# A change to a kernel

A Trainium2 kernel in raw Bass. Each change is traced through the code before it is run; then its result is given, and at the end why.

## The inputs

From the reference program:

~~~python
D_MODEL = 1024
BATCH = 1
SEQ = 256
DEPTH = 1
DEC_BATCH = 1
DEC_SEQ = 64
PAST_LEN = 128
CHUNK = 64
SSM_HEADS = 16
SSM_HEAD_DIM = 64
D_SSM = SSM_HEADS * SSM_HEAD_DIM
SSM_GROUPS = 2
D_STATE = 128
CONV_W = 4
D_CONV = D_SSM + 2 * SSM_GROUPS * D_STATE
SSD_CHUNK = CHUNK
ATT_HEADS = 8
ATT_HEAD_DIM = 64
D_ATT = ATT_HEADS * ATT_HEAD_DIM
LEFT_CHUNKS = 8
ATT_LEFT = LEFT_CHUNKS * CHUNK
BAND = ATT_LEFT + CHUNK
REL_CLIP = 128
ATT_SCALE = ATT_HEAD_DIM ** -0.5
D_MIX = D_SSM + D_ATT
D_IN_PROJ = D_SSM + D_CONV + SSM_HEADS + 3 * D_ATT
N_EXPERTS = 32
TOP_K = 4
D_FF = D_MODEL
SWIGLU_ALPHA = 1.702
SWIGLU_LIMIT = 7.0
MOE_BLOCK = 128
EPS = 1e-5
kernel_name = "hybrid_ssd_chunkattn_moe_stream_step"
_drawn_inputs = setup_inputs
def setup_inputs(seed: int = 0) -> dict:
    key = jax.random.key(seed)
    ks = jax.random.split(key, 25)
    f32 = jnp.float32
    nrm = lambda k, shape, s: jax.random.normal(k, shape, f32) * s
    att_rows = min(ATT_LEFT, PAST_LEN)
    dt0 = jnp.exp(jax.random.uniform(ks[10], (DEPTH, SSM_HEADS), f32, math.log(1e-3), math.log(1e-1)))
    return {
        'x_prompt': nrm(ks[0], (BATCH, SEQ, D_MODEL), 1.0),
        'x_sample': nrm(ks[1], (DEC_BATCH, DEC_SEQ, D_MODEL), 1.0),
        'cache_k': nrm(ks[2], (DEPTH, DEC_BATCH, att_rows, ATT_HEADS, ATT_HEAD_DIM), 1.0),
        'cache_v': nrm(ks[3], (DEPTH, DEC_BATCH, att_rows, ATT_HEADS, ATT_HEAD_DIM), 1.0),
        'state_conv': nrm(ks[4], (DEPTH, DEC_BATCH, CONV_W - 1, D_CONV), 1.0),
        'state_ssm': nrm(ks[5], (DEPTH, DEC_BATCH, SSM_HEADS, SSM_HEAD_DIM, D_STATE), 0.1),
        'norm_mix_g': 1.0 + nrm(ks[6], (DEPTH, D_MODEL), 0.02),
        'w_in': nrm(ks[7], (DEPTH, D_MODEL, D_IN_PROJ), D_MODEL ** -0.5),
        'conv_w': nrm(ks[8], (DEPTH, CONV_W, D_CONV), CONV_W ** -0.5),
        'conv_b': nrm(ks[9], (DEPTH, D_CONV), 0.02),
        'dt_bias': dt0 + jnp.log(-jnp.expm1(-dt0)),
        'a_log': jnp.log(jax.random.uniform(ks[11], (DEPTH, SSM_HEADS), f32, 1.0, 16.0)),
        'd_skip': 1.0 + nrm(ks[12], (DEPTH, SSM_HEADS), 0.1),
        'ssm_norm_g': 1.0 + nrm(ks[13], (DEPTH, D_SSM), 0.02),
        'att_norm_g': 1.0 + nrm(ks[14], (DEPTH, D_ATT), 0.02),
        'rel_bias_table': nrm(ks[15], (DEPTH, ATT_HEADS, 2 * REL_CLIP + 1), 0.1),
        'w_out': nrm(ks[16], (DEPTH, D_MIX, D_MODEL), D_MIX ** -0.5),
        'norm_ffn_g': 1.0 + nrm(ks[17], (DEPTH, D_MODEL), 0.02),
        'w_router': nrm(ks[18], (DEPTH, D_MODEL, N_EXPERTS), D_MODEL ** -0.5),
        'b_router': nrm(ks[19], (DEPTH, N_EXPERTS), 0.01),
        'w_gate_up': nrm(ks[20], (DEPTH, N_EXPERTS, D_MODEL, 2 * D_FF), D_MODEL ** -0.5),
        'b_gate_up': nrm(ks[21], (DEPTH, N_EXPERTS, 2 * D_FF), 0.02),
        'w_down': nrm(ks[22], (DEPTH, N_EXPERTS, D_FF, D_MODEL), D_FF ** -0.5),
        'b_down': nrm(ks[23], (DEPTH, N_EXPERTS, D_MODEL), 0.02),
        'norm_final_g': 1.0 + nrm(ks[24], (D_MODEL,), 0.02),
    }
def setup_inputs(seed=0):
    import zlib
    import numpy as np
    out = dict(_drawn_inputs(seed))
    spreads = {}
    factors = {'b_gate_up': 6.84, 'b_down': 7.736, 'norm_final_g': 2.837}
    for name, (base, spread) in spreads.items():
        noise = np.random.default_rng([zlib.crc32(name.encode()), seed]).standard_normal(out[name].shape)
        drawn = base * np.exp(spread * noise) if base else spread * noise
        out[name] = jnp.asarray(drawn.astype(out[name].dtype))
    for name, factor in factors.items():
        out[name] = (out[name] * factor).astype(out[name].dtype)
    return out
~~~

## The kernel

This version passes the check below. Parts that the changes do not touch are left out, as marked.

~~~python
import numpy as np
import concourse.bass as bass
from concourse import mybir
from contextlib import ExitStack
D = 1024
SP, SS = 256, 64
HEADS, P_HEAD, NSTATE, GROUPS = 16, 64, 128, 2
D_SSM = HEADS * P_HEAD
D_CONV = D_SSM + 2 * GROUPS * NSTATE
TAPS = 4
AH, AD = 8, 64
D_ATT = AH * AD
# ... lines 13 to 16 left out
NE, TOPK, F = 32, 4, 1024
# ... lines 18 to 20 left out
ROWS = [128, 128, 64]
NT = 3
# ... lines 23 to 26 left out
KD = D // 128
# ... lines 28 to 43 left out
KEYS = ([128], [128, 128], [PAST, SS])
# ... lines 45 to 48 left out
def build(nc, x_prompt, x_sample, cache_k, cache_v, state_conv, state_ssm,
# ... lines 50 to 58 left out
    X = mybir.AxisListType.X
    ctx = ExitStack()
    with ctx:
        def sb(name, shape, dt=f32):
            return ctx.enter_context(nc.sbuf_tensor(name, shape, dt))
# ... lines 64 to 71 left out
        r6 = sb("r6", [128, 4096])
        lg = sb("lg", [128, NT, NE])
        expo = sb("expo", [128, NT, NE])
        chosen = sb("chosen", [128, NT, NE])
        pg = sb("pg", [128, NE, 2 * NT])
        pcur = sb("pcur", [128, NT])
        gprev = sb("gprev", [128, NT])
        nbk = sb("nbk", [128, 4, NE])
        bej = sb("bej", [128, 2])
        before = sb("before", [1, NE], i32)
        blocks = sb("blocks", [1, 1], i32)
        expert_of = sb("expert_of", [1, 128], i32)
        place_of = sb("place_of", [1, 128], i32)
        with ExitStack() as early:
            def sb_early(name, shape):
                return early.enter_context(nc.sbuf_tensor(name, shape, f32))
# ... lines 88 to 94 stand in the diff
        spare = sb("spare", [128, 928])
        b_gu3 = sb("b_gu3", [128, 2 * D], bf16)
        yy2 = sb("yy2", [128, 2, HALF], f32r)
        def view(region, at, *dims):
            n = int(np.prod(dims))
            v = region[:, at:at + n]
            if len(dims) == 2:
                return v.rearrange("p (a b) -> p a b", b=dims[1])
            if len(dims) == 3:
                return v.rearrange("p (a b c) -> p a b c", b=dims[1], c=dims[2])
            return v
        x = view(r1, 0, NT, D)
        z = view(r1, 0, NT, D)
        hT = view(r2, 0, KD, HC)
        kt = view(r2, 0, NT, D_ATT)
        late_slot = ring[:, SLOTS - 1, :]
        s_raw = late_slot[:, 0:1024].rearrange("p (c n) -> p c n", n=NSTATE)
        cso = late_slot[:, 1024:1024 + D_CONV]
        mixS = late_slot[:, 0:8 * TC].rearrange("p (k n) -> p k n", n=TC)
        mixA = late_slot[:, 8 * TC:12 * TC].rearrange("p (k n) -> p k n", n=TC)
        s_out = (late_slot[:, 2560:3584].rearrange("p (c n) -> p c n", n=NSTATE), view(r2, 1536, 8, NSTATE))
        pad = view(r3, 0, CT, HC + 3)
        xs = view(r3, 0, NT, D)
        bt = view(r3, 3072, NT, 256)
        xn = view(r3, 0, NT, D)
        ot = xn[:, :, 0:D_ATT]
# ... lines 121 to 123 left out
        eq = r4[:, 0:NT * TOPK * NE].rearrange("p (t k e) -> p t k e", k=TOPK, e=NE)
# ... lines 125 to 140 left out
        scratch = view(r6, 3072, D)
        dau = view(r6, 0, 8, 128)
        ee2 = (view(r6, 1024, 8, 128), view(e3, 0, 8, 128))
        xdt2 = (view(r6, 2048, 8, P_HEAD), view(e3, 1024, 8, P_HEAD))
        xw2 = (view(r6, 2560, 8, P_HEAD), view(e3, 1536, 8, P_HEAD))
        yo = view(r6, 3072, 8, P_HEAD)
        gm = view(r6, 3584, GROUPS, 128)
        hfT = (view(r6, 0, KD, 128), view(r6, 1024, KD, 128), view(r6, 2048, KD, SS))
        squares = view(r2, 0, D)
        xe = view(r6, 0, HALF)
        xt = view(r6, 512, 4, 2, CAP)
        ug = view(r6, 1024, HALF)
        sg = view(r6, 1536, HALF)
        uu = view(r6, 2048, HALF)
        ac = view(r6, 2560, HALF)
        at = view(r6, 3072, 4, 2, CAP)
# ... lines 157 to 162 stand in the diff
        xrest = view(r2, 1536, D)
        gfin = view(r2, 512, D)
        lgp = (view(r2, 1024, 128), view(r2, 1152, 128), view(r2, 1280, SS))
        chosen01 = view(r2, 1408, NE)
        ident = sb("ident", [128, 128])
        identb = sb("identb", [128, 128], bf16)
        stack = sb("stack", [128, NE])
        row_of = sb("row_of", [128, NE])
        upper = sb("upper", [128, 128])
        lower = sb("lower", [128, 128])
        ones = sb("ones", [128, 128])
        iota = sb("iota", [128, TC + 1])
        rank = iota[:, 1:TC + 1]
        prevT = sb("prevT", [128, CT, 3])
        cst = sb("cst", [128, CT, 6])
# ... lines 178 to 199 left out
        ps4 = sb("ps4", [128, NT])
        pidx = sb("pidx", [128, 1])
        PS = ctx.enter_context(nc.psum_tensor("PS", [128, 8, 512], f32))
        table_d = nc.dram_tensor("bias_table_clipped", (AH, 383), f32)
        names = """consts gain_in head_in late_in eps_ready par_mm par_ready cvhist_in ext_out bias_in sraw_in gfin_in ssq xnorm
            hT_mm hT_ready hist_mm hist_ev ck_mm ck_ready sraw_mm sraw_ev proj_mm proj_ev conv_done silu_done dt_mm t2_mm t2_dve
            dtc_ready ln_done cst_ready cst_mm cso_ready cso_out ktv_out lane_mm lane_ev dau_ready seg_mm seg_exp gt_mm
            gm_ready ed_ready m_ready xw_ready y_mm y_ev yb_free hst_mm hst_ev sout_out sqrt2 rec2 mixn turn_mm mixS_ready
            qk_mm mx_ready exp_ready pT_mm pT_ready pv_mm o_ready sqrt5 att_mm mixA_ready out_mm out_ev
            sqrt3 rstd_ready xn_ready hf_mm hf_dve hf_act lgp_mm pl_ready lgt_mm chosen_ready chosen01_ready rexp pv_ready pos_mm route_ready p_ready xe_mm ct_mm xe_ev
            xt_mm xt_ev gu_mm gate_mm gs_used gs_used1 gs_used2 ds_used g_ready sig_ready glu_ready up_ready act_ready
            comb_mm o_ev c_ready at_mm at_ev d_mm yy_ready bej_ready bej_mm b_hi brow_ready yyl_ready sel_ready rows_in up_in
            gates_ready gates_mm hi_ready mid_ready rest_ready xb_ready pcur_ready gates_held sqrt4 fin_ready y_out
# ... lines 213 to 218 left out
        def bank(b, rows=128):
# ... lines 220 to 229 left out
        def _(sp):
# ... lines 231 to 245 left out
            sp.dma_start(x[0:SS, 2, :], x_sample[0, :, :]).then_inc(x_in[2], 16)
# ... lines 247 to 281 left out
            for t in range(2):
                sp.wait_ge(s["fin_ready"], t + 1)
                sp.dma_start(y_prompt[0, 128 * t:128 * t + 128, :], xn[:, t, :]).then_inc(s["y_out"], 16)
            sp.wait_ge(s["fin_ready"], 3)
            sp.dma_start(y_sample[0, :, :], xn[0:SS, 2, :]).then_inc(s["y_out"], 16)
            sp.wait_ge(s["y_out"], 48)
            sp.wait_ge(s["ktv_out"], 6 * 16)
# ... lines 289 to 291 left out
        def _(pool):
            g = nc.gpsimd
            npc = [0]
            def step(ins):
                npc[0] += 1
                ins.then_inc(s["pchain"], 1)
                pool.wait_ge(s["pchain"], npc[0])
            for m in (upper, lower, ident, ones):
                step(g.memset(m[:, :], 0.0 if m is ident else 1.0))
            step(g.affine_select(out=ident[:, :], in_=ident[:, :], compare_op=ALU.not_equal, fill=1.0,
                                 base=0, pattern=[[-1, 128]], channel_multiplier=1))
            step(g.affine_select(out=upper[:, :], in_=upper[:, :], compare_op=ALU.is_ge, fill=0.0,
                                 base=0, pattern=[[1, 128]], channel_multiplier=-1))
            step(g.affine_select(out=lower[:, :], in_=lower[:, :], compare_op=ALU.is_gt, fill=0.0,
                                 base=0, pattern=[[-1, 128]], channel_multiplier=1))
            step(g.iota(iota_i, pattern=[[1, TC + 1]], base=0, channel_multiplier=0))
            step(g.tensor_copy(iota[:, :], iota_i))
            step(g.iota(pidx_i, pattern=[[0, 1]], base=0, channel_multiplier=1))
            step(g.tensor_copy(pidx[:, :], pidx_i))
            step(g.tensor_copy(identb[:, :], ident[:, :]))
# ... lines 312 to 317 stand in the diff
            def late(dst, src):
                pool.dma_start(dst, src).then_inc(s["late_in"], 16)
            late(ck[:, :], cache_k[0, 0].rearrange("n h d -> n (h d)"))
            late(cv[:, :], cache_v[0, 0].rearrange("n h d -> n (h d)"))
            late(wr[:, :, :], w_router[0].rearrange("(k p) n -> p k n", p=128))
            late(brt[:, :], b_router[0:1, :].to_broadcast([128, NE]))
            pool.dma_start(s_raw, state_ssm[0, 0].rearrange("(c a) p n -> (a p) c n", a=2)).then_inc(s["sraw_in"], 16)
# ... lines 325 to 331 stand in the diff
                else:
                    pool.wait_ge(s["hst_ev"], 2)
                pool.dma_start(dst[0, 0].rearrange("(c a) p n -> (a p) c n", a=2), s_out[n]).then_inc(s["sout_out"], 16)
            def residual(t):
                pool.wait_ge(s["sqrt2"], t + 1)
                if t < 2:
                    pool.wait_ge(s["lane_mm"], LANE_MIX[t])
                else:
                    pool.wait_ge(s["turn_mm"], 1)
                src = x_prompt[0, 128 * t:128 * t + 128, :] if t < 2 else x_sample[0, :, :]
                pool.dma_start(x[0:ROWS[t], t, :], src).then_inc(xres_in[t], 16)
            def bias_rows(m, arrived):
                for part in PART_ROWS:
                    pool.dma_start(b_gu[part:part + NE, m, :], b_gate_up[0][:, D * m:D * m + D]).then_inc(arrived, 16)
            residual(0)
            state_out(0, ssm_prompt)
# ... lines 348 to 350 left out
            for t in range(NT):
# ... lines 352 to 354 left out
                pool.dma_start(kd.rearrange("n h d -> n (h d)"), kt[0:rows, t, :]).then_inc(s["ktv_out"], 16)
                pool.dma_start(vd.rearrange("n h d -> n (h d)"), vt[0:rows, t, :]).then_inc(s["ktv_out"], 16)
            state_out(1, ssm_sample)
            pool.wait_ge(s["y_ev"], 6)
            bias_rows(1, s["up_in"])
            for c in range(4):
                pool.dma_start(b_dn[32 * c:32 * c + 32], b_down[0][:, 512 * (c // 2):512 * (c // 2) + 512])\
                    .then_inc(s["up_in"], 16)
            residual(2)
            pool.wait_ge(s["sout_out"], 2 * 16)
            for m in range(2):
                raw, parts = b_gu[:, m, :], b_gu3[:, D * m:D * m + D]
                pool.wait_ge(s["b_hi"], 2 * m + 1)
                step(g.memset(parts[NE:2 * NE], 0.0))
                for low in PART_ROWS[1:]:
                    step(g.tensor_tensor(raw[low:128], raw[low:128], parts[low:128], ALU.subtract))
                    last = g.tensor_copy(parts[low:128], raw[low:128])
                    if low < PART_ROWS[-1]:
                        step(last)
                last.then_inc(s["brow_ready"], 1)
                pool.wait_ge(s["brow_ready"], m + 1)
            for t in (1, 2):
# ... lines 377 to 386 stand in the diff
        @block.scalar
        def _(act):
            a = nc.scalar
            ac_n = [0]
            def step(ins):
                ac_n[0] += 1
                ins.then_inc(s["achain"], 1)
                act.wait_ge(s["achain"], ac_n[0])
            def gain(dst, src):
                act.dma_start(dst, src).then_inc(s["gain_in"], 16)
            def head(dst, src):
                act.dma_start(dst, src).then_inc(s["head_in"], 16)
            for at0, src in ((0, norm_mix_g[0]), (8, norm_ffn_g[0]), (16, ssm_norm_g[0]), (24, att_norm_g[0]), (28, conv_b[0])):
                k = src.shape[0] // 128
                gain(praw[at0:at0 + k, :], src.rearrange("(k p) -> k p", p=128))
            gain(praw[40:88, :], conv_w[0].rearrange("j (k p) -> (j k) p", p=128))
# ... lines 403 to 406 left out
            for t in range(NT):
# ... lines 408 to 410 left out
                a.activation(stat[0:rows, 3 + t:4 + t], stat[0:rows, t:t + 1], ACT.Sqrt,
                             scale=1.0 / D, bias=stat[0:rows, 10:11]).then_inc(s["ssq"], 1)
# ... lines 413 to 420 left out
            def copy_rows(dst, t, cols, b, func=ACT.Copy):
                if t < 2:
                    return a.activation(dst[:, t, cols], PS[:, b, :], func)
                for q in range(2):
                    last = a.activation(dst[0:SS, t, cols.start + 256 * q:cols.start + 256 * q + 256],
                                        PS[64 * q:64 * q + 64, b, 0:256], func)
                return last
            for c in range(CT):
                act.wait_ge(s["proj_mm"], c + 1)
                a.activation(pad[:, c, 3:3 + HC], PS[:, c % 4, 0:HC], ACT.Copy).then_inc(s["proj_ev"], 1)
# ... lines 431 to 438 left out
            for h in range(2):
                for t in range(NT):
                    n = CT + NT * h + t
                    act.wait_ge(s["proj_mm"], n + 1)
                    copy_rows(z, t, slice(512 * h, 512 * h + 512), n % 4, ACT.Silu).then_inc(s["proj_ev"], 1)
# ... lines 444 to 448 left out
            def feature_out(c):
                a.activation(qk[:, c, :], PS[:, lane(), 0:HC], ACT.Copy).then_inc(s["lane_ev"], 1)
            def values_out(t):
                copy_rows(vt, t, slice(0, 512), lane()).then_inc(s["lane_ev"], 1)
            def keys_out(t):
                a.activation(kt[0:ROWS[t], t, :], PS[0:ROWS[t], lane(), :], ACT.Copy).then_inc(s["lane_ev"], 1)
# ... lines 455 to 462 left out
            def state_rows(n, q, b):
                return a.activation(s_out[n][:, 4 * q:4 * q + 4, :], bank(b).rearrange("p (k n) -> p k n", k=4), ACT.Copy)
# ... lines 465 to 474 left out
                a.activation(ee2[i % 2][0:rows, :, 0:rows], seg_ps(PS, rows), ACT.Exp).then_inc(s["seg_exp"], 1)
# ... lines 476 to 495 left out
            def exponents(i):
                t, rows = i // 2, ROWS[i // 2]
                nk = (128, 256, PAST + SS)[t]
# ... lines 499 to 540 left out
            for q in range(2):
                a.activation(z[0:SS, 2, 512 * q:512 * q + 512], z[0:SS, 2, 512 * q:512 * q + 512], ACT.Identity,
                             scale=stat[0:SS, 18 + q:19 + q]).then_inc(s["mixn"], 1)
# ... lines 544 to 550 left out
            a.activation(b_gu3[:, 0:D], b_gu[:, 0, :], ACT.Copy).then_inc(s["b_hi"], 1)
            exponents(2)
            act.wait_ge(s["up_in"], 7 * 16)
            a.activation(yy2[:, 0, :], b_dn, ACT.Copy).then_inc(s["b_hi"], 1)
            a.activation(b_gu3[:, D:2 * D], b_gu[:, 1, :], ACT.Copy).then_inc(s["b_hi"], 1)
            norm_att(0)
            exponents(3)
            act.wait_ge(s["sout_out"], 16)
            attended_out(0)
            exponents(4)
            norm_att(1)
            attended_out(1)
            exponents(5)
            act.wait_ge(s["ktv_out"], 6 * 16)
            def mean_square(t):
                rows = ROWS[t]
                act.wait_ge(s["out_ev"], (12, 14, OUT_PARTS)[t])
                step(a.activation(squares[0:rows], x[0:rows, t, :], ACT.Square, accum_out=stat[0:rows, t:t + 1]))
                a.activation(stat[0:rows, 3 + t:4 + t], stat[0:rows, t:t + 1], ACT.Sqrt,
# ... lines 570 to 579 stand in the diff
                a.activation(xn[0:rows, t, :], x[0:rows, t, :], ACT.Identity, scale=stat[0:rows, 6 + t:7 + t])\
                    .then_inc(s["xn_ready"], 1)
            def half_turned(t):
                rows = ROWS[t]
                act.wait_ge(s["hf_mm"], 2 * t + 2)
                a.activation(hfT[t][:, 4:8, :], PS[:, hf_banks(t)[1], :].rearrange("p (k n) -> p k n", k=4)[:, :, 0:rows],
                             ACT.Copy).then_inc(s["hf_act"], 1)
            mean_square(0)
            half_turned(0)
            norm_att(2)
            high_parts(0)
            middle_parts(0)
            mean_square(1)
            half_turned(1)
            normalised_rows(1)
            mean_square(2)
# ... lines 596 to 605 left out
            a.activation(xe, bank(3), ACT.Copy).then_inc(s["xe_ev"], 1)
            act.wait_ge(s["gates_mm"], 1)
            a.activation(place[:, 0:TC], PS[:, 4, 0:TC], ACT.Copy).then_inc(s["c_ready"], 1)
            act.wait_ge(s["route_ready"], 1)
            total = act.value_load(blocks[0:1, 0:1], min_val=NE, max_val=MAX_BLOCKS)
            with act.Fori(0, total) as b:
# ... lines 612 to 615 left out
                a.activation(place[:, :], PS[:, 5, 0:128 * NT], ACT.Copy).then_inc(s["c_ready"], 1)
                act.wait_ge(s["xe_mm"], b + 2)
                a.activation(xe, bank(3), ACT.Copy).then_inc(s["xe_ev"], 1)
                act.wait_ge(s["at_mm"], b + 1)
                a.activation(at.rearrange("p a b c -> p (a b c)"), bank(4), ACT.Copy).then_inc(s["at_ev"], 1)
                act.wait_ge(s["d_mm"], b + 1)
                a.activation(yy2[:, 0, :], bank(2), ACT.Copy).then_inc(s["yy_ready"], 1)
            for t in range(NT):
                act.wait_ge(s["o_ev"], 6 * total + 2 * t + 4)
                step(a.activation(r6[0:ROWS[t], 0:D], x[0:ROWS[t], t, :], ACT.Square,
                                  accum_out=stat[0:ROWS[t], t:t + 1]))
                a.activation(stat[0:ROWS[t], 3 + t:4 + t], stat[0:ROWS[t], t:t + 1], ACT.Sqrt,
                             scale=1.0 / D, bias=stat[0:ROWS[t], 10:11]).then_inc(s["sqrt4"], 1)
        @block.vector
        def _(dve):
            v = nc.vector
            vc = [0]
            def step(ins):
                vc[0] += 1
                ins.then_inc(s["vchain"], 1)
                dve.wait_ge(s["vchain"], vc[0])
# ... lines 637 to 663 left out
            for c in range(CT):
                dve.wait_ge(s["proj_ev"], c + 1)
                step(v.tensor_copy(pad[:, c, 259:262], prevT[:, c, :]))
                step(v.tensor_scalar(conv[:, c, :], pad[:, c, 0:HC], cw[:, c, 0:1], cb[:, c:c + 1], ALU.mult, ALU.add))
                for j in range(1, TAPS):
                    ins = v.scalar_tensor_tensor(conv[:, c, :], pad[:, c, j:j + HC], cw[:, c, j:j + 1],
                                                 conv[:, c, :], ALU.mult, ALU.add)
# ... lines 671 to 683 left out
            for t in range(NT):
                step(v.tensor_tensor(dA[0:ROWS[t], t, :], PS[0:ROWS[t], 4, 16 * t:16 * t + 16],
                                     dtb[0:ROWS[t], :], ALU.add))
# ... lines 687 to 695 left out
            step(v.tensor_tensor(dt[:, :, :], dA[:, :, :], dtt[:, :, :], ALU.add))
# ... lines 697 to 709 left out
            def segments(i):
                t, gg, rows = i // 2, i % 2, ROWS[i // 2]
                v.tensor_tensor(dau[0:rows, :, 0:rows], bc(dA[0:rows, t, 8 * gg:8 * gg + 8].unsqueeze(2), rows, 8, rows),
                                bc(upper[0:rows, 0:rows].unsqueeze(1), rows, 8, rows), ALU.mult)\
                    .then_inc(s["dau_ready"], 1)
            def operands(i):
                t, gg, rows = i // 2, i % 2, ROWS[i // 2]
                hs = slice(8 * gg, 8 * gg + 8)
                xdt, xw, ee = xdt2[i % 2], xw2[i % 2], ee2[i % 2]
                if gg == 0:
                    dve.wait_ge(s["ed_ready"], t + 1)
                    ins = v.tensor_tensor(gm[0:rows, :, 0:rows],
                                          PS[0:rows, 0, 64:320].rearrange("p (g n) -> p g n", g=2)[:, :, 0:rows],
                                          bc(upper[0:rows, 0:rows].unsqueeze(1), rows, 2, rows), ALU.mult)
# ... lines 724 to 749 left out
            def add_part(t, h, b, scale):
                if t < 2:
                    xx = x[:, t, 512 * h:512 * h + 512]
                    last = v.scalar_tensor_tensor(xx, bank(b), scale, xx, ALU.mult, ALU.add)
                else:
                    for q in range(2):
                        xx = x[0:SS, 2, 512 * h + 256 * q:512 * h + 256 * q + 256]
                        part = PS[64 * q:64 * q + SS, b, 0:256]
                        if scale is None:
                            last = v.tensor_tensor(xx, xx, part, ALU.add)
                        else:
                            last = v.scalar_tensor_tensor(xx, part, scale[64 * q:64 * q + SS], xx, ALU.mult, ALU.add)
# ... lines 762 to 767 left out
            for i in range(6):
                t, gg, rows = i // 2, i % 2, ROWS[i // 2]
                hs = slice(8 * gg, 8 * gg + 8)
# ... lines 771 to 781 left out
                zh = z[0:rows, t, 512 * gg:512 * gg + 512].rearrange("p (h d) -> p h d", d=P_HEAD)
                hh = (hst, hst_s)[t // 2][:, 512 * gg:512 * gg + 512].rearrange("p (h d) -> p h d", d=P_HEAD)
                step(v.tensor_tensor(acc[0:rows], acc[0:rows], heads(4, rows), ALU.add))
                if t:
                    step(v.tensor_tensor(yo[0:rows], heads(5, rows),
                                         bc(edec[0:rows, t, 8 * gg:8 * gg + 8].unsqueeze(2), rows, 8, P_HEAD), ALU.mult))
                    step(v.tensor_tensor(hh, hh, bc(edec[:, t, 32 + 8 * gg:40 + 8 * gg].unsqueeze(2), 128, 8, P_HEAD), ALU.mult))
                    v.tensor_tensor(hh, hh, heads(6, 128), ALU.add).then_inc(s["yb_free"], 1)
                    step(v.tensor_tensor(acc[0:rows], acc[0:rows], yo[0:rows], ALU.add))
                else:
                    v.tensor_copy(hh, heads(6, 128)).then_inc(s["yb_free"], 1)
                if i == 0:
                    dve.wait_ge(s["proj_ev"], CT + 2 * NT)
                v.tensor_tensor(zh, acc[0:rows], zh, ALU.mult).then_inc(s["y_ev"], 1)
                if i in (3, 5):
                    u = (i - 3) // 2
# ... lines 798 to 804 stand in the diff
                dve.wait_ge(s["qk_mm"], i + 1)
                if i:
                    dve.wait_ge(s["pT_mm"], i)
                step(v.scalar_tensor_tensor(
                    sc[0:rows, :, 0:nk],
                    PS[0:rows, 2 * (i % 2):2 * (i % 2) + 2, :].rearrange("p b (h n) -> p (b h) n", h=2)[:, :, 0:nk],
                    float(AD) ** -0.5, backwards(bias[0:rows, 4 * hg:4 * hg + 4, :], 255 - b0, nk), ALU.mult, ALU.add))
                if i:
                    sums_turned(i - 1)
                v.tensor_reduce(mx[0:rows, :], sc[0:rows, :, 0:nk], axis=X, op=ALU.max, negate=True)\
                    .then_inc(s["mx_ready"], 1)
            def sums_turned(i):
                if i:
                    dve.wait_ge(s["o_ready"], i)
                step(v.reciprocal(rs[:, :], sm[:, :]))
            def attended(i):
                t, hg, rows = i // 2, i % 2, ROWS[i // 2]
                dve.wait_ge(s["pv_mm"], i + 1)
# ... lines 823 to 835 left out
            v.reciprocal(stat[0:SS, 18:20], stat[0:SS, 18:20]).then_inc(s["rec2"], 1)
# ... lines 837 to 861 left out
            attended(4)
            dve.wait_ge(s["b_hi"], 2)
            step(v.tensor_tensor(yy2[:, 1, :], b_dn, yy2[:, 0, :].bitcast(f32), ALU.subtract))
            dve.wait_ge(s["sqrt5"], 2)
            step(v.reciprocal(stat[:, 17:18], stat[:, 17:18]))
            weights_turned(5)
            sums_turned(5)
            add_att(2)
            def rstd(t):
                rows = ROWS[t]
                dve.wait_ge(s["sqrt3"], t + 1)
                return v.reciprocal(stat[0:rows, 6 + t:7 + t], stat[0:rows, 3 + t:4 + t])
            def normalised_rows(t):
                rows = ROWS[t]
                v.tensor_scalar(xn[0:rows, t, :], x[0:rows, t, :], stat[0:rows, 6 + t:7 + t], None, ALU.mult)\
                    .then_inc(s["xn_ready"], 1)
# ... lines 878 to 887 stand in the diff
                    dve.wait_ge(s["hf_mm"], 2 * t + h + 1)
                    last = v.tensor_copy(hfT[t][:, 4 * h:4 * h + 4, :],
                                         PS[:, hf_banks(t)[h], :].rearrange("p (k n) -> p k n", k=4)[:, :, 0:rows])
                last.then_inc(s["hf_dve"], 1)
            def partial_logits(t):
                dve.wait_ge(s["lgp_mm"], t + 1)
                v.tensor_copy(lgp[t], PS[:, lgt_bank(t), 0:ROWS[t]]).then_inc(s["pl_ready"], 1)
            def logits_max(t):
                rows = ROWS[t]
                dve.wait_ge(s["lgt_mm"], t + 1)
                step(v.scalar_tensor_tensor(lg[0:rows, t, :], PS[0:rows, lgt_bank(t), 256:256 + NE], stat[0:rows, 6 + t:7 + t],
                                            brt[0:rows, :], ALU.mult, ALU.add))
                step(v.max(m8[:, t, :], lg[:, t, :]))
            def top_four(t):
                rows = ROWS[t]
                step(v.max_index(i8[:, t, :], m8[:, t, :], lg[:, t, :]))
# ... lines 904 to 911 stand in the diff
            turned(0)
            attended(5)
            dve.wait_ge(s["att_mm"], 3)
            v.tensor_tensor(mixA[:, :, TCOL[2]:TC], PS[:, 1, :].rearrange("p (k n) -> p k n", n=128)[:, :, 0:SS],
                            bc(gout[:, 8:12].unsqueeze(2), 128, 4, SS), ALU.mult).then_inc(s["mixA_ready"], 1)
            step(rstd(0))
            normalised_rows(0)
            dve.wait_ge(s["sqrt5"], 3)
            step(v.reciprocal(stat[SS:128, 20:21], stat[0:SS, 20:21]))
            step(v.reciprocal(stat[0:SS, 20:21], stat[0:SS, 20:21]))
            rest(0, slice(0, D))
            add_att(3)
            low_parts(0, slice(0, D))
            step(v.memset(place[:, TC:128 * NT].bitcast(f32), 0.0))
            step(v.memset(nbk[:, 3, :], 0.0))
# ... lines 927 to 940 left out
            dve.wait_ge(s["chosen_ready"], 2)
            v.tensor_tensor(chosen01, chosen[:, 0, :], chosen[:, 1, :], ALU.add).then_inc(s["chosen01_ready"], 1)
# ... lines 943 to 945 left out
            v.tensor_tensor(expo[:, :, :], lg[:, :, :], bc(m8[:, :, 0:1], 128, NT, NE), ALU.subtract).then_inc(s["rexp"], 1)
            dve.wait_ge(s["chosen_ready"], 3)
            rest(2, slice(0, HALF))
# ... lines 949 to 967 left out
            def accumulate(n, t):
                rows = ROWS[t]
                for h in range(2):
                    dve.wait_ge(s["comb_mm"], n + 2 * t + h + 1)
                    xx = x[0:rows, t, 512 * h:512 * h + 512]
                    v.scalar_tensor_tensor(xx, PS[0:rows, out_banks(t)[h], :], gprev[0:rows, t:t + 1], xx, ALU.mult, ALU.add)\
                        .then_inc(s["o_ev"], 1)
            one_hots(0, 0, 0)
            selector(0)
            low_parts(2, slice(0, HALF))
            count, nb, upto = PS[:, 2, 0:NE], nbk[:, 0, :], nbk[:, 1, :]
            step(v.tensor_scalar(nb, count, float(CAP), 1.0, ALU.is_gt, ALU.add))
            for m in range(2, TC // CAP):
                step(v.scalar_tensor_tensor(nb, count, float(CAP * m), nb, ALU.is_gt, ALU.add))
            step(v.tensor_tensor_scan(upto, nb, nbk[:, 3, :], 0.0, ALU.add, ALU.add))
            step(v.tensor_scalar(nbk[:, 2, :], upto, pidx[:, 0:1], None, ALU.is_le))
            step(v.tensor_tensor(nbk[:, 3, :], nbk[:, 2, :], nb, ALU.mult))
            step(v.tensor_reduce(bej[:, :], nbk[:, 2:4, :], axis=X, op=ALU.add))
            v.tensor_tensor(bej[:, 1:2], pidx[:, :], bej[:, 1:2], ALU.subtract).then_inc(s["bej_ready"], 1)
            step(v.tensor_tensor(nb[0:1], upto[0:1], nb[0:1], ALU.subtract))
            step(v.tensor_copy(before[:, :], nb[0:1]))
            step(v.tensor_copy(blocks[:, :], upto[0:1, NE - 1:NE]))
# ... lines 990 to 996 stand in the diff
            dve.wait_ge(s["gates_ready"], 1)
            step(v.tensor_copy(pg[:, :, NT:2 * NT].rearrange("p e t -> p t e"), gates4[:, :, 0, :]))
            dve.wait_ge(s["bej_mm"], 1)
            step(v.tensor_scalar(expert_of[:, :], PS[0:1, 7, 0:128], float(NE - 1), None, ALU.min))
            v.tensor_scalar(place_of[:, :], PS[0:1, 7, 128:256], 0.0, None, ALU.max).then_inc(s["route_ready"], 1)
            dve.wait_ge(s["route_ready"], 1)
            dve.sem_inc(s["o_ev"], 2)
            gathered(0)
            total = dve.value_load(blocks[0:1, 0:1], min_val=NE, max_val=MAX_BLOCKS)
            dve.wait_ge(s["c_ready"], 1)
            for low in (NE, 3 * NE):
                v.tensor_tensor(place[low:low + NE, 0:TC], PS[low:low + NE, 4, 0:TC],
                                place[low:low + NE, 0:TC].bitcast(f32), ALU.subtract).then_inc(s["gates_held"], 1)
            dve.wait_ge(s["gates_held"], 2)
            dve.sem_inc(s["yyl_ready"], 1)
            with dve.Fori(0, total) as b:
# ... lines 1013 to 1030 left out
                v.scalar_tensor_tensor(ac, uu, 1.0, sg, ALU.add, ALU.mult).then_inc(s["act_ready"], 1)
# ... lines 1032 to 1037 left out
                v.tensor_tensor(yy2[:, 1, :], bank(2), yy2[:, 0, :].bitcast(f32), ALU.subtract)\
# ... lines 1039 to 1043 left out
            for t in range(NT):
# ... lines 1045 to 1047 left out
                v.scalar_tensor_tensor(xn[0:rows, t, :], x[0:rows, t, :], stat[0:rows, 6 + t:7 + t],
                                       gfin[0:rows], ALU.mult, ALU.mult).then_inc(s["fin_ready"], 1)
        @block.tensor
        def _(pe):
            mm = nc.tensor.matmul
# ... lines 1053 to 1080 left out
            def features(w, m):
                def emit(b):
                    for k in range(KD):
                        last = mm(PS[:, b, 0:HC], w[:, k, 128 * m:128 * m + 128], hT[:, k, :],
# ... lines 1085 to 1087 left out
            def rows_by(b, t, lhs, rhs, first, end):
                if t < 2:
                    return mm(PS[:, b, :], lhs, rhs, start=first, stop=end)
                for q in range(2):
                    last = mm(PS[64 * q:64 * q + 64, b, 0:256], lhs, rhs[:, 256 * q:256 * q + 256],
# ... lines 1093 to 1100 left out
            def dt_rows(b):
                for k in range(KD):
                    last = mm(PS[0:HEADS, b, 0:HC], wdt[:, k, :], hT[:, k, :], start=(k == 0), stop=(k == KD - 1))
# ... lines 1104 to 1120 left out
            for t in range(NT):
                for k in range(KD):
                    last = mm(PS[0:ROWS[t], 4, 16 * t:16 * t + 16], hT[:, k, HCOL[t]:HCOL[t] + ROWS[t]], wdt[:, k, :],
# ... lines 1124 to 1131 left out
            for t in range(NT):
                rows, hc = ROWS[t], slice(HCOL[t], HCOL[t] + ROWS[t])
# ... lines 1134 to 1182 left out
            def sums(t):
                rows, hc = ROWS[t], slice(HCOL[t], HCOL[t] + ROWS[t])
# ... lines 1185 to 1187 left out
                mm(PS[0:rows, 0, 0:16], upper[0:rows, 0:rows], dA[0:rows, t, :], start=True, stop=True)
                mm(PS[0:rows, 0, 16:32], lower[0:rows, 0:rows], dA[0:rows, t, :], start=True, stop=True)
                mm(PS[:, 0, 32:48], ones[0:rows, :], dA[0:rows, t, :], start=True, stop=True)
                for q in range(2):
                    last = mm(PS[0:rows, 0, 64 + 128 * q:64 + 128 * q + rows], conv[:, XT + q, hc],
                              conv[:, XT + 2 + q, hc], start=True, stop=True)
                last.then_inc(s["gt_mm"], 1)
            def segment_sums(i):
# ... lines 1196 to 1201 left out
                for q in range(2):
                    last = mm(PS[0:rows, 2 + q, 0:4 * rows], lower[0:rows, 0:rows], dau[0:rows, 4 * q:4 * q + 4, 0:rows],
                              start=True, stop=True)
                last.then_inc(s["seg_mm"], 1)
            def chunk_outputs(i):
                t, gg, rows = i // 2, i % 2, ROWS[i // 2]
                hc = slice(HCOL[t], HCOL[t] + rows)
# ... lines 1209 to 1214 left out
                for h in range(8):
                    mm(PS[0:rows, 4, 64 * h:64 * h + 64], ee[0:rows, h, 0:rows], xdt[0:rows, h, :], start=True, stop=True)
                if t:
                    mm(PS[0:rows, 5, :], conv[:, XT + 2 + gg, hc], state[:, 512 * gg:512 * gg + 512], start=True, stop=True)
                mm(PS[:, 6, :], bt[0:rows, t, 128 * gg:128 * gg + 128], xw[0:rows].rearrange("p h d -> p (h d)"),
# ... lines 1220 to 1282 left out
            def scores(i):
# ... lines 1284 to 1286 left out
                for h in range(4):
                    head = head_of(hg, h)
                    par = slice(64 * (head % 2), 64 * (head % 2) + 64)
                    q_ = qk[par, head // 2, HCOL[t]:HCOL[t] + rows]
                    o = PS[0:rows, 2 * (i % 2) + h // 2, :]
                    at0 = 256 * (h % 2)
                    if t < 2:
                        nk = 128 * (t + 1)
                        last = mm(o[:, at0:at0 + nk], q_, qk[par, 4 + head // 2, 0:nk], start=True, stop=True)
                    else:
                        mm(o[:, at0:at0 + PAST], q_, ckT[par, head // 2, :], start=True, stop=True)
                        last = mm(o[:, at0 + PAST:at0 + PAST + SS], q_,
                                  qk[par, 4 + head // 2, HCOL[2]:HCOL[2] + SS], start=True, stop=True)
# ... lines 1300 to 1312 left out
            def weigh_values(i):
# ... lines 1314 to 1318 left out
                for h in range(4):
                    head = head_of(hg, h)
                    for kk, nk in enumerate(keys):
                        c = len(keys) * h + kk
                        if t == 2:
                            vals = (cv[:, :], vt[0:SS, 2, :])[kk]
                        else:
                            vals = vt[:, kk, :]
                        last = mm(PS[0:rows, 6, 64 * h:64 * h + 64], pT[0:nk, c, 0:rows],
                                  vals[:, 64 * head:64 * head + 64], start=(kk == 0), stop=(kk == len(keys) - 1))
                last.then_inc(s["pv_mm"], 1)
# ... lines 1330 to 1335 left out
            def att_part(n):
# ... lines 1337 to 1345 left out
                for c in range(4):
                    lhs, rhs = mixA[:, c, TCOL[t]:TCOL[t] + ROWS[t]], w[:, c, 512 * h:512 * h + 512]
                    if t < 2:
                        last = mm(bank(b), lhs, rhs, start=(c == 0), stop=(c == 3))
                    else:
                        for q in range(2):
                            last = mm(PS[64 * q:64 * q + 64, b, 0:256], lhs, rhs[:, 256 * q:256 * q + 256],
# ... lines 1353 to 1362 left out
            def partial_logits(t):
# ... lines 1364 to 1366 left out
                for j in range(2):
                    for q in range(4):
                        last = mm(PS[32 * q:32 * q + NE, lgt_bank(t), 0:ROWS[t]], wr[:, 2 * q + j, :], hfT[t][:, 2 * q + j, :],
                                  start=(j == 0), stop=(j == 1))
                last.then_inc(s["lgp_mm"], 1)
            def logits(t):
                pe.wait_ge(s["pl_ready"], t + 1)
                mm(PS[0:ROWS[t], lgt_bank(t), 256:256 + NE], lgp[t], stack[:, :], start=True, stop=True).then_inc(s["lgt_mm"], 1)
# ... lines 1375 to 1395 left out
            for k in range(8):
                last = tr(PS[:, 6, 64 * k:64 * k + 64], z[0:SS, 2, 128 * k:128 * k + 128])
# ... lines 1398 to 1425 left out
            att_part(4)
            logits(0)
            turn_rows(1)
            att_part(5)
            partial_logits(1)
            pe.wait_ge(s["chosen_ready"], 1)
            mm(PS[:, 6, 0:NE], upper[:, :], chosen[:, 0, :], start=True, stop=True)
            mm(PS[:, 6, NE:2 * NE], ones[:, :], chosen[:, 0, :], start=True, stop=False)
            turn_rows(2)
            logits(1)
            partial_logits(2)
            logits(2)
            pe.wait_ge(s["chosen_ready"], 2)
            mm(PS[:, 6, NE:2 * NE], upper[:, :], chosen[:, 1, :], start=False, stop=True).then_inc(s["pos_mm"], 1)
            pe.wait_ge(s["chosen01_ready"], 1)
# ... lines 1441 to 1458 stand in the diff
                for c in range(4):
                    last = tr(PS[:, 3, 128 * c:128 * c + 128], every_fourth(xe, c))
                last.then_inc(s["xt_mm"], 1)
            def places(b):
                for t in range(NT):
                    last = mm(PS[:, 5, 128 * t:128 * t + 128], pm[:, t, :], identb[:, :], start=True, stop=True)
                last.then_inc(s["ct_mm"], 1)
            def combine(b, t):
                if t == 0:
                    pe.wait_ge(s["yy_ready"], b + 2)
                    pe.wait_ge(s["yyl_ready"], b + 2)
                    pe.wait_ge(s["c_ready"], b + 2)
                if t != 1:
                    pe.wait_ge(s["o_ev"], 6 * (b + 1) + t + 2)
                for part in range(2):
                    for h in range(2):
                        half = slice(64 * h, 64 * h + 64)
                        last = mm(PS[:, out_banks(t)[h], :], place[half, 128 * t:128 * t + 128], yy2[half, part, :],
                                  start=(part == 0), stop=(part == 1))
                        if part:
# ... lines 1479 to 1493 left out
            with pe.Fori(0, total) as b:
# ... lines 1495 to 1497 left out
                for m in range(2):
                    for h in range(2):
                        mm(PS[64 * h:64 * h + 64, m, :], sel[:, :], b_gu3[:, D * m + 512 * h:D * m + 512 * h + 512],
                           start=True, stop=False)
                for c in range(GU_CHUNKS):
# ... lines 1503 to 1507 left out
                    def gate_up(kk, m):
                        k = 2 * c + kk
                        for h in range(2):
                            last = mm(PS[64 * h:64 * h + 64, m, :], xt[:, k % 4, k // 4, :],
                                      w[:, kk, D * m + 512 * h:D * m + 512 * h + 512],
# ... lines 1513 to 1537 left out
                for c in range(DN_CHUNKS):
# ... lines 1539 to 1541 left out
                    for kk in range(4):
                        for h in range(2):
                            last = mm(PS[64 * h:64 * h + 64, 2, :], at[:, kk, c, :],
# ... lines 1545 to 1576 left out
_OUTS = [(1, SP, D), (1, SS, D), (1, 1, SP, AH, AD), (1, 1, SP, AH, AD), (1, 1, TAPS - 1, D_CONV),
         (1, 1, HEADS, P_HEAD, NSTATE), (1, 1, SS, AH, AD), (1, 1, SS, AH, AD), (1, 1, TAPS - 1, D_CONV),
# ... lines 1579 to 1595 left out
~~~

## The check

Each version is built for the chip and then run in the instruction-level simulator with its race detector on. The run must end, and the outputs must be finite and agree with the reference within bounds. A version can fail by a data race, a semaphore race, a deadlock, NaN or inf, wrong values, a read of memory that it has not written, or a refusal by the build. The simulator fills memory that was never written with NaN and refuses most reads of bytes that still belong to an earlier tile. The race detector takes semaphore waits and drains, with what follows from them, as order. Queue order serves between TensorE's matmuls and transposes, except in the row-tile case below; on another engine it does not order a compute instruction's write after an earlier compute instruction's read, whatever the distance. It also counts as data races, when nothing orders them, two engines on one PSUM bank and 32-partition quadrant, reads included; two matmuls from different row tiles of one tiling mode into one bank and quadrant; and two Pool instructions in which different Q7 cores both read or both write the same 16 partitions, the cores being counted from each operand's start partition. A wait on an engine's compute instruction covers its earlier compute instructions. Most reads of SBUF or PSUM bytes last written under another tensor's name are refused, padding included.

## Change 1, to the kernel above

~~~diff
--- before.py
+++ after.py
@@ -88,7 +88,7 @@
             e1 = sb_early("e1", [128, 1536])
             e2 = sb_early("e2", [128, 1536])
             e3 = sb_early("e3", [128, 2048])
-        xb2 = sb("xb2", [128, 3, D], bf16)
+        xb2 = sb("xb2", [128, 2, D], bf16)
         place = sb("place", [128, 128 * NT], f32r)
         sel = sb("sel", [128, CAP], bf16)
         pm = sb("pm", [128, NT, 128], bf16)
@@ -157,6 +157,12 @@
         xb = [view(r4, 384, 1536).bitcast(bf16).rearrange("p (a n) -> p a n", a=3),
               view(r4, 1920, 1536).bitcast(bf16).rearrange("p (a n) -> p a n", a=3),
               xb2]
+        def remainder(t, cols):
+            return xrest[:, cols] if t < 2 else xrest[64:128, cols]
+        def middle_part(t, cols):
+            return xb[t][:, 1, cols] if t < 2 else xb2[64:128, 0, cols]
+        def low_part(t, cols):
+            return xb[t][:, 2, cols] if t < 2 else xb2[64:128, 1, cols]
         gates4 = view(r6, 3584, NT, 4, NE)
         b_gu = view(r5, 0, 2, D)
         b_dn = view(r5, 2048, HALF)
@@ -312,6 +318,7 @@
             step(g.tensor_tensor(row_of[:, :], ident[:, 0:NE], ident[:, 2 * NE:3 * NE], ALU.add))
             step(g.tensor_tensor(row_of[:, :], row_of[:, :], ident[:, 3 * NE:4 * NE], ALU.add))
             step(g.tensor_tensor(stack[:, :], row_of[:, :], ident[:, NE:2 * NE], ALU.add))
+            step(g.memset(xb2[0:64, 1, :], 0.0))
             step(g.memset(pad[:, :, 0:3], 0.0))
             step(g.memset(hT[:, :, 256:259], 0.0))
             g.memset(stat[:, :], 1.0).then_inc(s["consts"], 1)
@@ -325,7 +332,6 @@
             pool.wait_ge(s["cso_ready"], 3)
             pool.dma_start(conv_prompt[0, 0], cso[0:3, :]).then_inc(s["cso_out"], 16)
             pool.dma_start(conv_sample[0, 0], cso[3:6, :]).then_inc(s["cso_out"], 16)
-            step(g.memset(xn[64:128, 2, :], 0.0))
             def state_out(n, dst):
                 if n == 0:
                     pool.wait_ge(s["lane_ev"], LANE_STATE)
@@ -377,10 +383,12 @@
                 cols = slice(0, D) if t == 1 else slice(HALF, D)
                 pool.wait_ge(s["hi_ready"], t + 1)
                 pool.wait_ge(s["xb_ready"], t)
-                g.tensor_tensor(xrest[:, cols], xn[:, t, cols], xb[t][:, 0, cols], ALU.subtract).then_inc(s["rest_ready"], 1)
+                g.tensor_tensor(remainder(t, cols), xn[0:ROWS[t], t, cols], xb[t][0:ROWS[t], 0, cols], ALU.subtract)\
+                    .then_inc(s["rest_ready"], 1)
                 pool.wait_ge(s["rest_ready"], (0, 2, 4)[t])
                 pool.wait_ge(s["mid_ready"], t + 1)
-                g.tensor_tensor(xb[t][:, 2, cols], xrest[:, cols], xb[t][:, 1, cols], ALU.subtract).then_inc(s["xb_ready"], 1)
+                g.tensor_tensor(low_part(t, cols), remainder(t, cols), middle_part(t, cols), ALU.subtract)\
+                    .then_inc(s["xb_ready"], 1)
             pool.wait_ge(s["ktv_out"], 6 * 16)
             pool.wait_ge(s["gates_held"], 1)
             pool.dma_start(gfin, norm_final_g.rearrange("(a n) -> a n", a=1).to_broadcast([128, D])).then_inc(s["gfin_in"], 16)
@@ -570,10 +578,10 @@
                              scale=1.0 / D, bias=stat[0:rows, 10:11]).then_inc(s["sqrt3"], 1)
             def high_parts(t):
                 act.wait_ge(s["xn_ready"], t + 1)
-                a.activation(xb[t][:, 0, :], xn[:, t, :], ACT.Copy).then_inc(s["hi_ready"], 1)
+                a.activation(xb[t][0:ROWS[t], 0, :], xn[0:ROWS[t], t, :], ACT.Copy).then_inc(s["hi_ready"], 1)
             def middle_parts(t):
                 act.wait_ge(s["rest_ready"], (1, 2, 4)[t])
-                a.activation(xb[t][:, 1, :], xrest, ACT.Copy).then_inc(s["mid_ready"], 1)
+                a.activation(middle_part(t, slice(0, D)), remainder(t, slice(0, D)), ACT.Copy).then_inc(s["mid_ready"], 1)
             def normalised_rows(t):
                 rows = ROWS[t]
                 act.wait_ge(s["rstd_ready"], t)
@@ -798,7 +806,6 @@
                     dve.wait_ge(s["sqrt2"], u + 1)
                     ss = stat[0:ROWS[u], 12 + 3 * u:14 + 3 * u]
                     step(v.reciprocal(ss, ss))
-            step(v.memset(chosen[64:128, 2, :], 0.0))
             def softmax(i):
                 t, hg, rows = i // 2, i % 2, ROWS[i // 2]
                 nk, b0 = ((128, 128), (256, 0), (PAST + SS, 0))[t]
@@ -878,10 +885,12 @@
             def rest(t, cols):
                 dve.wait_ge(s["hi_ready"], t + 1)
                 dve.wait_ge(s["xb_ready"], t)
-                v.tensor_tensor(xrest[:, cols], xn[:, t, cols], xb[t][:, 0, cols], ALU.subtract).then_inc(s["rest_ready"], 1)
+                v.tensor_tensor(remainder(t, cols), xn[0:ROWS[t], t, cols], xb[t][0:ROWS[t], 0, cols], ALU.subtract)\
+                    .then_inc(s["rest_ready"], 1)
             def low_parts(t, cols):
                 dve.wait_ge(s["mid_ready"], t + 1)
-                v.tensor_tensor(xb[t][:, 2, cols], xrest[:, cols], xb[t][:, 1, cols], ALU.subtract).then_inc(s["xb_ready"], 1)
+                v.tensor_tensor(low_part(t, cols), remainder(t, cols), middle_part(t, cols), ALU.subtract)\
+                    .then_inc(s["xb_ready"], 1)
             def turned(t):
                 rows = ROWS[t]
                 for h in range(2 if t == 2 else 1):
@@ -904,8 +913,10 @@
                 step(v.tensor_copy(ix[:, t, :], i8[:, t, :]))
                 step(v.tensor_tensor(eq[:, t, :, :], bc(iota[:, 0:NE].unsqueeze(1), 128, TOPK, NE),
                                      bc(ix[:, t, 0:TOPK].unsqueeze(2), 128, TOPK, NE), ALU.is_equal))
-                v.tensor_reduce(chosen[0:rows, t, :], eq[0:rows, t, :, :].rearrange("p k e -> p e k"), axis=X, op=ALU.add)\
-                    .then_inc(s["chosen_ready"], 1)
+                for at0 in range(0, 128, rows):
+                    last = v.tensor_reduce(chosen[at0:at0 + rows, t, :], eq[0:rows, t, :, :].rearrange("p k e -> p e k"),
+                                           axis=X, op=ALU.add)
+                last.then_inc(s["chosen_ready"], 1)
             def positions(t0, t1, found):
                 step(v.tensor_tensor(pg[:, :, t0:t1].rearrange("p e t -> p t e"), found.rearrange("p (t e) -> p t e", e=NE),
                                      chosen[:, t0:t1, :], ALU.mult))
@@ -990,7 +1001,6 @@
             dve.wait_ge(s["pv_ready"], 1)
             step(v.tensor_tensor(expo[:, :, :], expo[:, :, :], chosen[:, :, :], ALU.mult))
             step(v.tensor_reduce(ps4[:, :], expo[:, :, :], axis=X, op=ALU.add))
-            step(v.memset(ps4[SS:128, 2:3], 1.0))
             step(v.reciprocal(ps4[:, :], ps4[:, :]))
             v.tensor_tensor(gates4, bc(expo[:, :, :].unsqueeze(2), 128, NT, 4, NE),
                             bc(ps4[:, :].unsqueeze(2).unsqueeze(3), 128, NT, 4, NE), ALU.mult).then_inc(s["gates_ready"], 1)
@@ -1441,18 +1451,19 @@
             mm(PS[:, 5, 0:NE], ones[:, :], chosen01, start=True, stop=False)
             mm(PS[:, 2, 0:NE], ones[:, :], chosen01, start=True, stop=False)
             pe.wait_ge(s["chosen_ready"], 3)
-            mm(PS[:, 5, 0:NE], upper[0:SS, :], chosen[0:SS, 2, :], start=False, stop=True)
+            for at0 in (0, SS):
+                mm(PS[at0:at0 + SS, 5, 0:NE], upper[0:SS, 0:SS], chosen[0:SS, 2, :], start=False, stop=True)
             mm(PS[:, 2, 0:NE], ones[0:SS, :], chosen[0:SS, 2, :], start=False, stop=True).then_inc(s["pos_mm"], 1)
             def gather(b):
                 pe.wait_ge(s["p_ready"], 3 * b + 3)
                 for t in range(NT):
                     if isinstance(b, int):
                         pe.wait_ge(s["xb_ready"], (1, 2, 4)[t])
-                    for part in range(3):
+                    for part in range(3 if t < 2 else 2):
                         for h in range(2):
                             last = mm(PS[64 * h:64 * h + 64, 3, :], pm[:, t, 64 * h:64 * h + 64],
                                       xb[t][:, part, 512 * h:512 * h + 512], start=(t == 0 and part == 0),
-                                      stop=(t == NT - 1 and part == 2))
+                                      stop=(t == NT - 1 and part == 1))
                 last.then_inc(s["xe_mm"], 1)
             def turn(b):
                 pe.wait_ge(s["xe_ev"], b + 1)
~~~

### Trace

1. The diff, hunk by hunk.
- `xb2` shrinks from `[128, 3, D]` to `[128, 2, D]` bf16.
- `remainder`, `middle_part` and `low_part` send t=2 to partitions 64 to 127 of `xrest` and `xb2`.
- Pool gains a memset of `xb2[0:64, 1, :]` before `consts` and loses the memset of `xn[64:128, 2, :]`.
- The Pool remainder and low part, the ScalarE high and middle parts, and the VectorE `rest` and `low_parts` take the new slices. Counts stay.
- The memset of `chosen[64:128, 2, :]` goes. `top_four` writes the upper half instead.
- The memset of `ps4[SS:128, 2:3]` goes.
- TensorE writes bank 5 in two 64-row matmuls, and `gather` takes two parts for t=2.

2. Does the packed arithmetic hold? At t=2, slot 0 has high in rows 0 to 63 and middle in rows 64 to 127. Slot 1 has zero, then low. If `pm[:, 2, :]` repeats its one-hot rows, part 0 adds high and middle, and part 1 adds 0 and low. `range(0, 128, 64)` gives 0 and 64, so `chosen` repeats. For t=0 and 1 only 0 is visited. The idea is sound.

3. Do the bank 5 matmuls keep the old sum? The first one, `ones` with `chosen01`, starts over 128 partitions. Each addition uses `start=False` on 64 rows. By the Trainium skill's PSUM page, a matmul without the first flag adds where bits are set. Both additions use input partitions 0 to 63, one row tile, and TensorE completes matmuls in order. The repeated positions are right.

4. Does `ps4` divide by zero now? For t=2, `expo` is multiplied by `chosen`, and rows 64 to 127 now select four entries. The rows of `lg` there may be stale, and their initialisation is left out. TensorE still reads `chosen[0:SS, 2]` for counts, so no token is counted twice. The finite value of the upper gates cannot be settled from printed lines.

5. Do the counts fit? `rest_ready` goes 1 (VectorE, t=0), 2 (Pool, t=1), then 3 and 4 for the halves of t=2. ScalarE waits for `(1, 2, 4)`. `xb_ready` goes 1, 2, then 3 and 4, and `gather` waits for `(1, 2, 4)`. These agree.

6. Are the Pool operands safe? The remainder reads partitions 0 to 63 and writes 64 to 127. Cores counted from each start are 0 to 3 on both. The t=1 operations used cores 4 to 7 on the upper partitions, but `pool.wait_ge(s["xb_ready"], 2)` covers them. `rest_ready` at 4 precedes the low part, whose two inputs both start at 64. The VectorE inputs share quadrant 0 in `rest` and quadrant 2 in `low_parts`. These close.

7. Where do the bytes of `xb2` lie? `e1`, `e2` and `e3` are entered in `early`, which ends before `xb2` is allocated, so their space is reused. Bytes per partition: 6144 + 6144 + 8192 = 20480. The old later tensors are `xb2` 6144, `place` 1536, `sel` 128 (`sel[:, :]` feeds 64-row outputs, so CAP is 64), `pm` 768, `spare` 3712, `b_gu3` 4096 and `yy2` 4096. The sum is exactly 20480. So `ident`, the next allocation, formerly began just past the early region.

8. What moves with 2048 bytes gone? `spare` is unchanged, so the sum becomes 18432. From the start of the early region:
- `place` 4096 to 5632, `sel` to 5760, `pm` to 6528, `spare` to 10240.
- `b_gu3` 10240 to 14336, `yy2` to 18432.
- `ident` 18432 to 18944, `identb` to 19200, `stack` to 19328, `row_of` to 19456.
- `upper` 19456 to 19968, `lower` 19968 to 20480.

`e3` covers 12288 to 20480. All six constants now lie in its last 2048 bytes. `b_gu3` also gains the last 2048 bytes of `e2`.

9. Is that tail written while the constants live? `xw2` is `(view(r6, 2560, 8, P_HEAD), view(e3, 1536, 8, P_HEAD))`. Its second entry is `e3` columns 1536 to 2047, bytes 18432 to 20480: exactly the six constants. Pool fills them once before `consts`. `operands(i)` selects `xw2[i % 2]`, and `chunk_outputs` consumes `xw` in every trip. Trips 1, 3 and 5 therefore put decay-weighted values in those bytes, under the name `e3`. The printed lines never refill the constants.

10. Who reads the constants later? First trips: i=0 uses `r6`, harmless; i=1 overwrites. In a middle trip, i=3, `segments(3)` reads `upper[0:rows, 0:rows]` and `segment_sums(3)` reads `lower`. Whatever lookahead the omitted lines use, i=5, `gm` at later even trips, and the route's `mm(PS[:, 6, 0:NE], upper[:, :], chosen[:, 0, :], ...)` come after the write at i=1. Each is a read of bytes last written under another tensor's name. Omitted reads of `ident` on TensorE might also be unordered with the write, a possible race.

11. Does the new memset survive? `xb2[0:64, 1, :]` occupies bytes 2048 to 4096, inside `e1` (columns 512 to 1023). It is issued at the start, when the early tensors are still to be used. The lines that use `e1` are left out, so a clash at startup is possible but not shown. Likewise `b_gu3` over `e2`.

12. Weighing: the packing, counts and Pool cores hold. The shrink moves `ident` through `lower` beneath `xw2[1]`, and no printed line restores them. The refused read of an overwritten constant comes on every schedule. A race on the same bytes or on `e1` is the rival and could be reported sooner. Wrong values would need the refused reads to be allowed. The forecast is a read of another tensor's data.

Verdict before the run: it reads memory that it has not written, or goes out of bounds (chance of passing: 4 in 100).

### Result

The version failed with a data race.

~~~text
RaceCondition: Single-core race (core 0)
WRITE(e3) without proper synchronization with prior op READ(lower) which is PE instruction #299, but this WRITE is only synchronized with PE instructions through #290.
Prior Instruction I-1785 :  PE Matmult wait:S[seg_exp]>=1 out=[dt.float32@PS_set+1024:[[4096, 128], [1, 512]]] in=[dt.float32@r6_set:[[4096, 128], [1, 512]], dt.float32@lower_set:[[128, 128], [1, 128]]] start_tensor_calc=True stop_tensor_calc=True tile_size=(128, 128) tile_position=(0, 0) 
Current Instruction I-858 : DVE TensorTensor wait:S[vchain]>=65 out=[dt.float32@e3_set+1536:[[2048, 128], [1, 512]]] in=[dt.float32@e3_set+1024:[[2048, 128], [1, 512]], dt.float32@edec_set+24:[[144, 128], [1, 8], [0, 64]]] op=AluOpType.mult  update:S[xw_ready]++1
~~~

## Trying a fix

Steps 8 to 10 found it: the DVE write of `e3` at 1536 is `xw2[1]`, and `lower`, read by PE #299, lies there. A repair can restore the later addresses and also move step 11's early `xb2` memset over `e1`; padding beside `xb2` shifts nothing else.

~~~diff
--- before.py
+++ after.py
@@ -90,4 +90,5 @@
             e3 = sb_early("e3", [128, 2048])
         xb2 = sb("xb2", [128, 2, D], bf16)
+        early_tail = sb("early_tail", [128, D], bf16)
         place = sb("place", [128, 128 * NT], f32r)
         sel = sb("sel", [128, CAP], bf16)
@@ -319,5 +320,4 @@
             step(g.tensor_tensor(row_of[:, :], row_of[:, :], ident[:, 3 * NE:4 * NE], ALU.add))
             step(g.tensor_tensor(stack[:, :], row_of[:, :], ident[:, NE:2 * NE], ALU.add))
-            step(g.memset(xb2[0:64, 1, :], 0.0))
             step(g.memset(pad[:, :, 0:3], 0.0))
             step(g.memset(hT[:, :, 256:259], 0.0))
@@ -890,4 +890,6 @@
             def low_parts(t, cols):
                 dve.wait_ge(s["mid_ready"], t + 1)
+                if t == 2:
+                    v.memset(xb2[0:SS, 1, :], 0.0)
                 v.tensor_tensor(low_part(t, cols), remainder(t, cols), middle_part(t, cols), ALU.subtract)\
                     .then_inc(s["xb_ready"], 1)
~~~

The 2048 bytes put `place` at 6144 again and `ident` at 20480, beyond `e3`, so `xw2[1]` meets no constant. The memset now follows `mid_ready` at 3, hence ScalarE's writes of `xb2`, and precedes VectorE's `xb_ready` increment, which `gather` counts. It touches rows 0 to 63 only, so the low parts stay intact. The remaining risk is the upper rows of `lg` and the gates, whose initialisation is not printed; that is smaller than the evidence for the repair. Chance of passing: 84 in 100.

The patched version passed the check.

The pass confirms that restoring the later addresses cures the reported race. The patch gives up the 2048 bytes that the smaller `xb2` saved, held by the unused `early_tail`, and adds a memset to VectorE's work behind `mid_ready`. No run tested that move alone, so the need for it is a guess about left-out uses of `e1`. The patched version was not run on a chip.

## Why change 1 failed

What decides the case is the check's rule that on overlapping bytes a write after another engine's read needs an order made by waits or drains. Before the change the addresses protected these lines: `ident` began at 20480, where `e3` ends, so no order was needed between the q=0 matmul of `segment_sums`, likely for trip 1, and the write of `xw2[1]` in that trip.

A chip would be harmed. The printed code never refills `lower` or `upper`, and later trips and the routing matmuls read them, so their values are lost even if the reported read happens to finish first.

The trace in hindsight. Steps 7 to 9 found the overlap correctly. Step 10 fell short after "i=0 uses `r6`, harmless; i=1 overwrites". Those words are true, but for `lower` it looked only at reads after the write, and it kept a possible race for omitted reads of `ident`. `segment_sums` also reads `lower` for trip 1, and the old code had no reason to order that read against a write of `xw2[1]`. The printed `operands` shows a wait on `ed_ready` only for `gg == 0`. Some waits in both functions are left out, but this unprotected write after read was the first thing to test.

Step 12 then called the refused read certain on every schedule and the race a rival. The race needs no later trip, and it is what the run reported. The refused read was not reached.

Step 11 left the startup memset in `e1` as a possible second fault. The failing run does not report it. The patched version does not have it at startup: the memset stands in VectorE's `low_parts`, for t=2, after the wait on `mid_ready`.

To carry over. When a resized buffer shifts later allocations under a scoped region, recompute their byte ranges and test each new overlap in both directions: reads and writes still pending when the old region is written, as well as reads afterwards.
